# Double-buffered branch term in the merge phase, with the output phase's SBUF tensors reordered

A Trainium2 kernel in raw Bass, reviewed for correctness before it was run.

## The reference

~~~python
import jax
import jax.numpy as jnp
from jax import lax
import numpy as np
D_MODEL = 2048
BATCH = 1
SEQ = 512
DEPTH = 1
DEC_BATCH = 1
DEC_SEQ = 64
PAST_LEN = 128
CHUNK = 64
N_BRANCH = 3
BRANCH_W = 1024
POOL_WINDOWS = (2, 4, 8, 16)
N_POOL_GROUPS = 4
POOL_GROUP_W = BRANCH_W // N_POOL_GROUPS
POOL_STATE = 15
SB_HEADS = 8
SB_HEAD_DIM = BRANCH_W // SB_HEADS
SB_Q_BLOCK = 128
ML_HEADS = 4
ML_HEAD_DIM = BRANCH_W // ML_HEADS
F_BIAS_INIT = 3.0
RMS_EPS = 1e-6
NEG_BIG = -1e30
OFF_POOL = 0
OFF_SB_Q = OFF_POOL + BRANCH_W
OFF_SB_K = OFF_SB_Q + BRANCH_W
OFF_SB_V = OFF_SB_K + BRANCH_W
OFF_ML_Q = OFF_SB_V + BRANCH_W
OFF_ML_K = OFF_ML_Q + BRANCH_W
OFF_ML_V = OFF_ML_K + BRANCH_W
OFF_ML_O = OFF_ML_V + BRANCH_W
OFF_ML_I = OFF_ML_O + BRANCH_W
OFF_ML_F = OFF_ML_I + ML_HEADS
OFF_Z = OFF_ML_F + ML_HEADS
OFF_GATE = OFF_Z + N_BRANCH * BRANCH_W
IN_COLS = OFF_GATE + N_BRANCH * D_MODEL
kernel_name = "hybrid_pool_stickbreak_mlstm_stream_step"
def rmsnorm(x, g):
    xf = x.astype(jnp.float32)
    xf = xf * lax.rsqrt(jnp.mean(xf * xf, axis=-1, keepdims=True) + RMS_EPS)
    return (xf * g.astype(jnp.float32)).astype(x.dtype)
def pool_mixer(u, prev, pos0, w_pool, scale):
    b, t, c = u.shape
    full = jnp.concatenate([prev.astype(u.dtype), u], axis=1)
    cs = jnp.cumsum(jnp.concatenate([jnp.zeros((b, 1, c), jnp.float32), full.astype(jnp.float32)], axis=1), axis=1)
    pos = pos0 + jnp.arange(t, dtype=jnp.int32)
    base = POOL_STATE + 1
    outs = []
    for gi, w in enumerate(POOL_WINDOWS):
        lo, hi = gi * POOL_GROUP_W, (gi + 1) * POOL_GROUP_W
        wsum = cs[:, base:base + t, lo:hi] - cs[:, base - w:base - w + t, lo:hi]
        cnt = jnp.minimum(pos + 1, w).astype(jnp.float32)[None, :, None]
        pooled = wsum / cnt - u[:, :, lo:hi].astype(jnp.float32)
        outs.append(jnp.einsum('btc,cd->btd', pooled, w_pool[gi].astype(jnp.float32)))
    y = jnp.concatenate(outs, axis=-1) * scale.astype(jnp.float32)
    return y.astype(u.dtype), full[:, -POOL_STATE:]
def stick_breaking(q, k, v, q_pos0):
    b, tq, h, dh = q.shape
    scale = dh ** -0.5
    outs = []
    for start in range(0, tq, SB_Q_BLOCK):
        end = min(start + SB_Q_BLOCK, tq)
        kend = q_pos0 + end
        qb = q[:, start:end].astype(jnp.float32)
        kb = k[:, :kend].astype(jnp.float32)
        vb = v[:, :kend].astype(jnp.float32)
        z = jnp.einsum('bqhd,bkhd->bhqk', qb, kb) * scale
        qpos = q_pos0 + start + jnp.arange(end - start)
        kpos = jnp.arange(kend)
        valid = kpos[None, :] < qpos[:, None]
        log_1m = jnp.where(valid, jax.nn.log_sigmoid(-z), 0.0)
        after = lax.cumsum(log_1m, axis=3, reverse=True) - log_1m
        a = jnp.where(valid, jnp.exp(jax.nn.log_sigmoid(z) + after), 0.0)
        outs.append(jnp.einsum('bhqk,bkhd->bqhd', a, vb))
    return jnp.concatenate(outs, axis=1).astype(q.dtype)
def mlstm_chunkwise(q, k, v, i_pre, log_f, c0, n0, m0):
    b, t, h, dh = q.shape
    nc = -(-t // CHUNK)
    pad = nc * CHUNK - t
    f32 = jnp.float32
    def to_chunks(a, fill):
        a = a.astype(f32)
        a = jnp.pad(a, ((0, 0), (0, pad)) + ((0, 0),) * (a.ndim - 2), constant_values=fill)
        return a.reshape((b, nc, CHUNK) + a.shape[2:])
    qs = jnp.transpose(to_chunks(q, 0.0), (1, 0, 3, 2, 4))
    ks = jnp.transpose(to_chunks(k * (dh ** -0.5), 0.0), (1, 0, 3, 2, 4))
    vs = jnp.transpose(to_chunks(v, 0.0), (1, 0, 3, 2, 4))
    is_ = jnp.transpose(to_chunks(i_pre, NEG_BIG), (1, 0, 3, 2))
    fs = jnp.transpose(to_chunks(log_f, 0.0), (1, 0, 3, 2))
    causal = jnp.tril(jnp.ones((CHUNK, CHUNK), dtype=bool))
    def step(carry, inp):
        c, n, m = carry
        qc, kc, vc, ic, fc = inp
        bcum = jnp.cumsum(fc, axis=-1)
        d = bcum[..., :, None] - bcum[..., None, :] + ic[..., None, :]
        d = jnp.where(causal, d, -jnp.inf)
        g = bcum + m[..., None]
        m_t = jnp.maximum(g, jnp.max(d, axis=-1))
        w_intra = jnp.exp(d - m_t[..., None])
        w_inter = jnp.exp(g - m_t)
        s = jnp.einsum('bhld,bhsd->bhls', qc, kc) * w_intra
        num = jnp.einsum('bhls,bhsv->bhlv', s, vc) + w_inter[..., None] * jnp.einsum('bhlk,bhkv->bhlv', qc, c)
        den = jnp.sum(s, axis=-1) + w_inter * jnp.einsum('bhlk,bhk->bhl', qc, n)
        h_out = num / jnp.maximum(jnp.abs(den), jnp.exp(-m_t))[..., None]
        b_last = bcum[..., -1]
        m_new = m_t[..., -1]
        decay = jnp.exp(b_last + m - m_new)
        w_end = jnp.exp(b_last[..., None] - bcum + ic - m_new[..., None])
        c_new = decay[..., None, None] * c + jnp.einsum('bhs,bhsk,bhsv->bhkv', w_end, kc, vc)
        n_new = decay[..., None] * n + jnp.einsum('bhs,bhsk->bhk', w_end, kc)
        return (c_new, n_new, m_new), h_out
    (c_f, n_f, m_f), hs = lax.scan(step, (c0.astype(f32), n0.astype(f32), m0.astype(f32)), (qs, ks, vs, is_, fs))
    hs = jnp.transpose(hs, (1, 0, 3, 2, 4)).reshape(b, nc * CHUNK, h, dh)[:, :t]
    return hs, c_f, n_f, m_f
def trunk_layer(x, pos0, pool_prev, sb_k_past, sb_v_past, ml_c, ml_n, ml_m,
                g_pre, w_in, b_if, w_pool, pool_scale, ml_hnorm, w_branch, w_out, g_post):
    b, t, _ = x.shape
    f32 = jnp.float32
    xn = rmsnorm(x, g_pre)
    def cols(off, width):
        return jnp.einsum('btd,dc->btc', xn, w_in[:, off:off + width])
    pool_y, pool_new = pool_mixer(cols(OFF_POOL, BRANCH_W), pool_prev, pos0, w_pool, pool_scale)
    q_sb = cols(OFF_SB_Q, BRANCH_W).reshape(b, t, SB_HEADS, SB_HEAD_DIM)
    k_sb = cols(OFF_SB_K, BRANCH_W).reshape(b, t, SB_HEADS, SB_HEAD_DIM)
    v_sb = cols(OFF_SB_V, BRANCH_W).reshape(b, t, SB_HEADS, SB_HEAD_DIM)
    if sb_k_past is None:
        k_all, v_all = k_sb, v_sb
    else:
        k_all = jnp.concatenate([sb_k_past.astype(k_sb.dtype), k_sb], axis=1)
        v_all = jnp.concatenate([sb_v_past.astype(v_sb.dtype), v_sb], axis=1)
    sb_y = stick_breaking(q_sb, k_all, v_all, pos0).reshape(b, t, BRANCH_W)
    q_ml = cols(OFF_ML_Q, BRANCH_W).reshape(b, t, ML_HEADS, ML_HEAD_DIM)
    k_ml = cols(OFF_ML_K, BRANCH_W).reshape(b, t, ML_HEADS, ML_HEAD_DIM)
    v_ml = cols(OFF_ML_V, BRANCH_W).reshape(b, t, ML_HEADS, ML_HEAD_DIM)
    i_pre = cols(OFF_ML_I, ML_HEADS).astype(f32) + b_if[0].astype(f32)
    log_f = jax.nn.log_sigmoid(cols(OFF_ML_F, ML_HEADS).astype(f32) + b_if[1].astype(f32))
    h_ml, c_new, n_new, m_new = mlstm_chunkwise(q_ml, k_ml, v_ml, i_pre, log_f, ml_c, ml_n, ml_m)
    h_ml = h_ml * lax.rsqrt(jnp.mean(h_ml * h_ml, axis=-1, keepdims=True) + RMS_EPS)
    h_ml = h_ml * ml_hnorm.astype(f32).reshape(ML_HEADS, ML_HEAD_DIM)
    ml_y = (h_ml.reshape(b, t, BRANCH_W) * jax.nn.sigmoid(cols(OFF_ML_O, BRANCH_W).astype(f32))).astype(x.dtype)
    merged = None
    for bi, yb in enumerate((pool_y, sb_y, ml_y)):
        gated = yb * jax.nn.silu(cols(OFF_Z + bi * BRANCH_W, BRANCH_W))
        term = jax.nn.sigmoid(cols(OFF_GATE + bi * D_MODEL, D_MODEL)) * jnp.einsum('btw,wd->btd', gated, w_branch[bi])
        merged = term if merged is None else merged + term
    y = jnp.einsum('btd,de->bte', merged, w_out).astype(x.dtype)
    x_out = x + rmsnorm(y, g_post)
    return x_out, pool_new, k_sb, v_sb, c_new, n_new, m_new
def setup_inputs(seed: int = 0) -> dict:
    key = jax.random.key(seed)
    ks = jax.random.split(key, 20)
    nrm = jax.random.normal
    f32 = jnp.float32
    x_prompt = nrm(ks[0], (BATCH, SEQ, D_MODEL), f32)
    x_sample = nrm(ks[1], (DEC_BATCH, DEC_SEQ, D_MODEL), f32)
    cache_sb_k = nrm(ks[2], (DEPTH, DEC_BATCH, PAST_LEN, SB_HEADS, SB_HEAD_DIM), f32)
    cache_sb_v = nrm(ks[3], (DEPTH, DEC_BATCH, PAST_LEN, SB_HEADS, SB_HEAD_DIM), f32)
    state_pool = nrm(ks[4], (DEPTH, DEC_BATCH, POOL_STATE, BRANCH_W), f32)
    state_ml_c = 0.1 * nrm(ks[5], (DEPTH, DEC_BATCH, ML_HEADS, ML_HEAD_DIM, ML_HEAD_DIM), f32)
    state_ml_n = 0.1 * nrm(ks[6], (DEPTH, DEC_BATCH, ML_HEADS, ML_HEAD_DIM), f32)
    state_ml_m = 0.5 * nrm(ks[7], (DEPTH, DEC_BATCH, ML_HEADS), f32)
    g_pre = 1.0 + 0.05 * nrm(ks[8], (DEPTH, D_MODEL), f32)
    w_in = nrm(ks[9], (DEPTH, D_MODEL, IN_COLS), f32) * (D_MODEL ** -0.5)
    b_if = jnp.stack([0.1 * nrm(ks[10], (DEPTH, ML_HEADS), f32),
                      F_BIAS_INIT + 0.1 * nrm(ks[11], (DEPTH, ML_HEADS), f32)], axis=1)
    w_pool = nrm(ks[12], (DEPTH, N_POOL_GROUPS, POOL_GROUP_W, POOL_GROUP_W), f32) * (POOL_GROUP_W ** -0.5)
    pool_scale = 1.0 + 0.1 * nrm(ks[13], (DEPTH, BRANCH_W), f32)
    ml_hnorm = 1.0 + 0.05 * nrm(ks[14], (DEPTH, BRANCH_W), f32)
    w_branch = nrm(ks[15], (DEPTH, N_BRANCH, BRANCH_W, D_MODEL), f32) * (BRANCH_W ** -0.5)
    w_out = nrm(ks[16], (DEPTH, D_MODEL, D_MODEL), f32) * (D_MODEL ** -0.5)
    g_post = 1.0 + 0.05 * nrm(ks[17], (DEPTH, D_MODEL), f32)
    return {"x_prompt": x_prompt, "x_sample": x_sample,
            "cache_sb_k": cache_sb_k, "cache_sb_v": cache_sb_v, "state_pool": state_pool,
            "state_ml_c": state_ml_c, "state_ml_n": state_ml_n, "state_ml_m": state_ml_m,
            "g_pre": g_pre, "w_in": w_in, "b_if": b_if, "w_pool": w_pool, "pool_scale": pool_scale,
            "ml_hnorm": ml_hnorm, "w_branch": w_branch, "w_out": w_out, "g_post": g_post}
def reference(x_prompt, x_sample, cache_sb_k, cache_sb_v, state_pool, state_ml_c, state_ml_n, state_ml_m,
              g_pre, w_in, b_if, w_pool, pool_scale, ml_hnorm, w_branch, w_out, g_post):
    f32 = jnp.float32
    bp = x_prompt.shape[0]
    past_len = cache_sb_k.shape[2]
    xp, xs = x_prompt, x_sample
    pr = [[] for _ in range(6)]
    sa = [[] for _ in range(6)]
    for l in range(DEPTH):
        w = (g_pre[l], w_in[l], b_if[l], w_pool[l], pool_scale[l], ml_hnorm[l], w_branch[l], w_out[l], g_post[l])
        xp, *sp = trunk_layer(xp, 0, jnp.zeros((bp, POOL_STATE, BRANCH_W), xp.dtype), None, None,
                              jnp.zeros((bp, ML_HEADS, ML_HEAD_DIM, ML_HEAD_DIM), f32),
                              jnp.zeros((bp, ML_HEADS, ML_HEAD_DIM), f32),
                              jnp.zeros((bp, ML_HEADS), f32), *w)
        xs, *ss = trunk_layer(xs, past_len, state_pool[l], cache_sb_k[l], cache_sb_v[l],
                              state_ml_c[l], state_ml_n[l], state_ml_m[l], *w)
        for lst, a in zip(pr, sp):
            lst.append(a)
        for lst, a in zip(sa, ss):
            lst.append(a)
    p_pool, p_k, p_v, p_c, p_n, p_m = [jnp.stack(a, axis=0) for a in pr]
    s_pool, s_k, s_v, s_c, s_n, s_m = [jnp.stack(a, axis=0) for a in sa]
    return (xp, xs, p_k, p_v, p_pool, p_c, p_n, p_m, s_k, s_v, s_pool, s_c, s_n, s_m)
_drawn_inputs = setup_inputs
def setup_inputs(seed=0):
    import zlib
    import numpy as np
    out = dict(_drawn_inputs(seed))
    spreads = {}
    factors = {'cache_sb_k': 2.772, 'state_ml_n': 48.375, 'state_ml_m': 3.163, 'ml_hnorm': 3.575}
    for name, (base, spread) in spreads.items():
        noise = np.random.default_rng([zlib.crc32(name.encode()), seed]).standard_normal(out[name].shape)
        drawn = base * np.exp(spread * noise) if base else spread * noise
        out[name] = jnp.asarray(drawn.astype(out[name].dtype))
    for name, factor in factors.items():
        out[name] = (out[name] * factor).astype(out[name].dtype)
    return out
~~~

## The kernel before

This version failed with a data race:

~~~text
RaceCondition: Single-core race (core 0)
WRITE(term) without proper synchronization with prior op READ(term) which is DVE instruction #668, but this WRITE is only synchronized with DVE instructions through #667.
Prior Instruction I-6196 : DVE TensorTensor out=[dt.float32@merged_set:R[DVE_tmp_6203][[9216, 128], [1, 576]]] in=[dt.float32@merged_set:R[DVE_tmp_6203][[9216, 128], [1, 576]], dt.float32@term_set:[[576, 128], [1, 576]]] op=AluOpType.add  update:S[branch_done]++1
Current Instruction I-6207 : DVE TensorTensor wait:S[w_used]>=R[DVE_tmp_6174] out=[dt.float32@term_set:[[576, 128], [1, 576]]] in=[dt.float32@pp_set:[[2048, 128], [512, 2], [1, 288]], dt.float32@gsig_set+576:[[1152, 128], [1, 576]]] op=AluOpType.mult  update:S[psum_free0]++1
~~~

Parts that the change does not touch are left out, as marked.

~~~python
import concourse.bass as bass
from concourse import mybir
from contextlib import ExitStack
F32 = mybir.dt.float32
F32R = mybir.dt.float32r
ALU = mybir.AluOpType
ACT = mybir.ActivationFunctionType
AXX = mybir.AxisListType.X
P = 128
D = 2048
KD = D // P
W = 1024
KW = W // P
TP, TS = 512, 64
T = TP + TS
TH = T // 2
PAST = 128
SBH, DH = 8, 128
MLH, MDH = 4, 256
MC = MDH // P
PG = 4
WINDOWS = (2, 4, 8, 16)
PST = 15
EPS = 1e-6
NBR = 3
OFF_POOL, OFF_SQ, OFF_SK, OFF_SV = 0, W, 2 * W, 3 * W
OFF_MQ, OFF_MK, OFF_MV, OFF_MO, OFF_MI = 4 * W, 5 * W, 6 * W, 7 * W, 8 * W
OFF_Z = OFF_MI + 2 * MLH
OFF_G = OFF_Z + NBR * W
NT = TP // P
NB = NT + 1
UW = 2 * (PST + 1) + T
HK = 8
RAW, RING = 2, 4
POOL_IT, POOL_HALVES, POOL_TILES = PG, 8, 4
SB_IT, SB_HALVES, SB_TILES = SBH, 8, 4
ML_IT, ML_HALVES, ML_TILES = MLH, 20, 10
MG_IT, MG_HALVES, MG_TILES = NBR * 4, 12, 8
OUT_IT, OUT_HALVES, OUT_TILES = KD // 2, 4, 2
H_POOL, T_POOL = 2, 1
H_SB, T_SB = H_POOL + POOL_IT * POOL_HALVES, T_POOL + POOL_IT * POOL_TILES
H_ML, T_ML = H_SB + SB_IT * SB_HALVES, T_SB + SB_IT * SB_TILES
H_MG, T_MG = H_ML + ML_IT * ML_HALVES, T_ML + ML_IT * ML_TILES
H_OUT, T_OUT = H_MG + MG_IT * MG_HALVES, T_MG + MG_IT * MG_TILES
SB_BLOCKS = [(0, 0, 512, 0), (1, 512, 384, 128), (3, 896, 128, 384), (2, 1024, 256, 256),
             ("past", 1280, 64, TP), (4, 1344, 64, TP)]
SB_W = 1408
ML_BLOCKS = [(0, 0, 512, 0), (1, 512, 384, 128), (3, 896, 128, 384), (2, 1024, 256, 256),
             (4, 1280, 64, TP)]
ML_W = 1344
TOKEN0 = [0, 128, 256, 384, T - P]
EM_MAX = 45.0
DEN_MIN = 1e-14
VECTORS = 5
GATE_LOADS = 4
# ... lines 56 to 77 left out
def hybrid_layer(nc, x_prompt, x_sample, cache_sb_k, cache_sb_v, state_pool, state_ml_c, state_ml_n,
# ... lines 79 to 100 left out
    gated_dram = nc.dram_tensor("gated_scratch", (2 * NBR * KW * P, T), F32R, kind="Internal").ap()
    rows_dram = nc.dram_tensor("rows_scratch", (2, MLH * T), F32, kind="Internal").ap()
    gated_v = gated_dram.rearrange("(s k p) t -> p s k t", s=2, p=P)
    ctx = ExitStack()
    with ctx:
        def sb(name, shape, dt=F32, where=ctx):
            return where.enter_context(nc.sbuf_tensor(name, shape, dt))
        def sem(name):
            return ctx.enter_context(nc.semaphore(name))
        x_hi = sb("x_hi", [P, KD, T], F32R)
        x_lo = sb("x_lo", [P, KD, T], F32R)
        raw = sb("raw", [P, RAW, HK, P])
        w_hi = sb("w_hi", [P, RING, HK, P], F32R)
        w_lo = sb("w_lo", [P, RING, HK, P], F32R)
        ident = sb("ident", [P, P])
        ones = sb("ones", [P, P])
        negones = sb("negones", [P, P])
        negtri = sb("negtri", [P, P])
        small = sb("small", [P, 24])
        hnorm = sb("hnorm", [P, KW])
        pscale = sb("pscale", [P, KW])
        with ExitStack() as e:
            xt = sb("xt", [P, NB, D], where=e)
            gpre_b = sb("gpre_b", [P, D], where=e)
            junk = sb("junk", [P, D], where=e)
        with ExitStack() as e:
            G = sb("G", [P, MLH, T], where=e)
            EM = sb("EM", [P, MLH, T], where=e)
            wi = sb("wi", [P, MLH, TS], where=e)
            acol = sb("acol", [P, NB, MLH], where=e)
            wend = sb("wend", [P, MLH, NB], where=e)
            m0b = sb("m0b", [P, MLH], where=e)
            decay = sb("decay", [P, MLH], where=e)
            n0 = sb("n0", [P, MLH * MC], where=e)
            sig = sb("sig", [P, T], where=e)
            silu = sb("silu", [P, 2, T], where=e)
            gated = sb("gated", [P, T], where=e)
            g_hi = sb("g_hi", [P, T], F32R, where=e)
            g_lo = sb("g_lo", [P, T], F32R, where=e)
            with ExitStack() as e2:
                U = sb("U", [P, 2, UW], where=e2)
                sums = sb("sums", [P, 2, UW], where=e2)
                pooled = sb("pooled", [P, 2, T], where=e2)
                first = sb("first", [P, PST + 1], where=e2)
                inv_cnt = sb("inv_cnt", [P, PST + 1], where=e2)
                wp = sb("wp", [P, 1, 2, 2 * P], where=e2)
                spool = sb("spool", [PST, W], where=e2)
                pool_row = sb("pool_row", [PST, 4 * P], where=e2)
                state_row = sb("state_row", [P, KW, PST + 1], where=e2)
                if_rows = sb("if_rows", [2 * MLH, T], where=e2)
                softp = sb("softp", [2 * MLH, T], where=e2)
                lf = sb("lf", [2 * MLH, T], where=e2)
                fsel = sb("fsel", [MLH, T], where=e2)
                fcum = sb("fcum", [MLH, T], where=e2)
                arow = sb("arow", [MLH, T], where=e2)
                grow = sb("grow", [MLH, T], where=e2)
                frow = sb("frow", [MLH, T], where=e2)
            mask = sb("mask", [P, SB_W], where=e)
            XA = sb("XA", [P, SB_W], where=e)
            XB = sb("XB", [P, SB_W], where=e)
            qT = sb("qT", [P, MC, T], where=e)
            kT = sb("kT", [P, MC, T], where=e)
            vT = sb("vT", [P, MC, T], where=e)
            with ExitStack() as e2:
                XC = sb("XC", [P, SB_W], where=e2)
                k_tok = sb("k_tok", [P, (NB + 1) * P], where=e2)
                v_tok = sb("v_tok", [P, NB * P], where=e2)
                past_k = sb("past_k", [P, P], where=e2)
                past_v = sb("past_v", [P, P], where=e2)
            with ExitStack() as e2:
                mk_tok = sb("mk_tok", [P, NB, MDH], where=e2)
                mv_tok = sb("mv_tok", [P, NB, MDH + 1], where=e2)
                c0 = sb("c0", [P, MC, MDH], where=e2)
                og = sb("og", [P, MC, T], where=e2)
                num = sb("num", [P, MC, T], where=e2)
                den = sb("den", [P, T], where=e2)
                qw = sb("qw", [P, MC, TS], where=e2)
                n0b = sb("n0b", [P, MC, P], where=e2)
                n_out = sb("n_out", [P, 2, MLH * MC], where=e2)
        with ExitStack() as e:
            gt_hi = sb("gt_hi", [P, KW, T], F32R, where=e)
            gt_lo = sb("gt_lo", [P, KW, T], F32R, where=e)
            merged = sb("merged", [P, KD, T], where=e)
            gsig = sb("gsig", [P, 2, T], where=e)
            term = sb("term", [P, T], where=e)
        with ExitStack() as e:
            x_again = sb("x_again", [P, NB, D], where=e)
            y_tok = sb("y_tok", [P, NB, D], where=e)
            gpost_b = sb("gpost_b", [P, D], where=e)
            yT = sb("yT", [P, T], where=e)
            ysq = sb("ysq", [P, NB, P], where=e)
            ysums = sb("ysums", [P, NB, KD], where=e)
        ROWS = 2 * MLH
        ss_x, rs_x = small[:, 0:NB], small[:, NB:2 * NB]
        ss_y, rs_y = small[:, 10:10 + NB], small[:, 15:15 + NB]
        bif, m0row = small[0:ROWS, 20:21], small[0:MLH, 21:22]
        pp = ctx.enter_context(nc.psum_tensor("pp", [P, 4, 512], F32))
        M = ctx.enter_context(nc.psum_tensor("M", [P, 4 * 512], F32))
        def pair(t):
            return pp[:, 2 * (t.base % 2):2 * (t.base % 2) + 2, 0:TH]
        def two(ap):
            return ap.rearrange("p (b t) -> p b t", b=2)
        def evacuated(eng, t):
            eng.wait_ge(psum_free[t.base % 2], t.count(2))
        w_loaded = [sem(f"w_loaded{r}") for r in range(RAW)]
        w_hi_ready, w_lo_ready, w_used = sem("w_hi_ready"), sem("w_lo_ready"), sem("w_used")
        psum_free = [sem("psum_free0"), sem("psum_free1")]
        dve_steps, act_steps, pool_steps = sem("dve_steps"), sem("act_steps"), sem("pool_steps")
        x_loaded = [sem(f"x_loaded{m}") for m in range(NB)]
        vectors_loaded, consts_ready, small_cleared = sem("vectors_loaded"), sem("consts_ready"), sem("small_cleared")
        sq_done, ms_ready, root_x_ready = sem("sq_done"), sem("ms_ready"), sem("root_x_ready")
        xs_ready, xtr_done, xhi_done, xlo_done = sem("xs_ready"), sem("xtr_done"), sem("xhi_done"), sem("xlo_done")
        pool_turns, states_out = sem("pool_turns"), sem("states_out")
        sig_ready, dabs_ready = sem("sig_ready"), sem("dabs_ready")
        g_ready, ghi_ready, glo_ready, g_stored = sem("g_ready"), sem("ghi_ready"), sem("glo_ready"), sem("g_stored")
        spool_loaded, sptr_done, sptr_copied = sem("spool_loaded"), sem("sptr_done"), sem("sptr_copied")
        wp_loaded, pooled_ready, wpool_done = sem("wp_loaded"), sem("pooled_ready"), sem("wpool_done")
        urow_copied, urow_stored = sem("urow_copied"), sem("urow_stored")
        past_k_loaded, past_v_loaded = sem("past_k_loaded"), sem("past_v_loaded")
        ktr_done, ktok_ready, k_stored = sem("ktr_done"), sem("ktok_ready"), sem("k_stored")
        z_done, zs_ready, soft_ready = sem("z_done"), sem("zs_ready"), sem("soft_ready")
        L_ready, Lm_ready, after_done = sem("L_ready"), sem("Lm_ready"), sem("after_done")
        vtok_ready, v_stored, s_ready = sem("vtok_ready"), sem("v_stored"), sem("s_ready")
        a_ready, am_ready, av_done = sem("a_ready"), sem("am_ready"), sem("av_done")
        gate_dve, gate_act, gate_pe, fsel_loaded = sem("gate_dve"), sem("gate_act"), sem("gate_pe"), sem("fsel_loaded")
        gate_loads, m_stored, rows_stored = sem("gate_loads"), sem("m_stored"), sem("rows_stored")
        c0_loaded, mktr_done, mktok_ready, kw_ready = sem("c0_loaded"), sem("mktr_done"), sem("mktok_ready"), sem("kw_ready")
        D_ready, W_ready, Wm_ready = sem("D_ready"), sem("W_ready"), sem("Wm_ready")
        scores_done, sw_ready, mvtr_done, mvtok_ready = sem("scores_done"), sem("sw_ready"), sem("mvtr_done"), sem("mvtok_ready")
        num_done, num_ready, squares_ready = sem("num_done"), sem("num_ready"), sem("squares_ready")
        dmax_ready, dsq_ready, ssq_done, ssq_read, root_ready = sem("dmax_ready"), sem("dsq_ready"), sem("ssq_done"), sem("ssq_read"), sem("root_ready")
        state_done, state_ready, state_stored, n_stored = sem("state_done"), sem("state_ready"), sem("state_stored"), sem("n_stored")
        gt_loaded, merged_zero, branch_done = sem("gt_loaded"), sem("merged_zero"), sem("branch_done")
        mhi_ready, mlo_ready, late_loads = sem("mhi_ready"), sem("mlo_ready"), sem("late_loads")
        ytr_done, yg_ready, ysq_done = sem("ytr_done"), sem("yg_ready"), sem("ysq_done")
        yms_ready, root_y_ready, yout_ready, y_stored = sem("yms_ready"), sem("root_y_ready"), sem("yout_ready"), sem("y_stored")
        block = ctx.enter_context(nc.Block())
        @block.sync
        def _(sp):
            def load(n, src):
                if n.base >= RAW:
                    sp.wait_ge(w_lo_ready, n.value(1 - RAW))
                slot = n.base % RAW
                sp.dma_start(raw[:, slot, :, :], src).then_inc(w_loaded[slot], 16)
            def load_tile(n, col):
                load(n, w_in_v[:, 0:HK, bass.ds(col, P)])
                load(n + 1, w_in_v[:, HK:2 * HK, bass.ds(col, P)])
            for m in range(NT):
                sp.dma_start(xt[:, m, :], xp_v[:, m, :]).then_inc(x_loaded[m], 16)
            sp.dma_start(xt[0:TS, NT, :], x_sample[0, :, :]).then_inc(x_loaded[NT], 16)
            load_tile(At(0), OFF_MI)
            with sp.Fori(0, POOL_IT) as g:
                n = At(H_POOL, g, POOL_HALVES)
                for c, off in enumerate([OFF_POOL, OFF_POOL + P, OFF_Z, OFF_Z + P]):
                    load_tile(n + 2 * c, g * (2 * P) + off)
            with sp.Fori(0, SB_IT) as h:
                n = At(H_SB, h, SB_HALVES)
                for c, off in enumerate([OFF_SK, OFF_SQ, OFF_SV, OFF_Z + W]):
                    load_tile(n + 2 * c, h * P + off)
            with sp.Fori(0, ML_IT) as h:
                n = At(H_ML, h, ML_HALVES)
                for c, off in enumerate([OFF_MQ, OFF_MK, OFF_MV, OFF_MO, OFF_Z + 2 * W]):
                    for j in range(MC):
                        load_tile(n + (2 * MC * c + 2 * j), h * MDH + (off + j * P))
            with sp.Fori(0, NBR) as b:
                with sp.Fori(0, 4) as dd:
                    n = At(H_MG, b * 4 + dd, MG_HALVES)
                    for j in (0, 2):
# ... lines 269 to 285 left out
        def _(pe):
            def half(n, t, xh, xl, k0, opens, closes):
                pe.wait_ge(w_lo_ready, n.value(1))
                if opens and t.base >= 2:
                    evacuated(pe, t + (-2))
                slot, out = n.base % RING, pair(t)
                for k in range(HK):
                    for s, (ws, xs) in enumerate(((w_hi, xh), (w_hi, xl), (w_lo, xh))):
# ... lines 294 to 487 left out
        def _(act):
# ... lines 489 to 498 left out
            def sigmoid_for_dve(n_last, t):
                act.wait_ge(w_used, n_last.value(1))
                nc.scalar.activation(two(sig[:, :]), pair(t), ACT.Sigmoid).then_inc(sig_ready, 1)
            def gated_hi(k):
                act.wait_ge(g_ready, k)
# ... lines 504 to 590 left out
            with act.Fori(0, ML_IT) as i:
# ... lines 592 to 598 left out
                act.wait_ge(w_used, (n + 13).value(1))
                nc.scalar.activation(two(og[:, 0, :]), pair(t + 6), ACT.Sigmoid).then_inc(psum_free[(t + 6).base % 2], 1)
                split2(n + 16)
                act.wait_ge(w_used, (n + 15).value(1))
                nc.scalar.activation(two(og[:, 1, :]), pair(t + 7), ACT.Sigmoid).then_inc(psum_free[(t + 7).base % 2], 1)
                act.wait_ge(num_ready, i + 1)
                nc.scalar.activation(den[:, :], den[:, :], ACT.Abs).then_inc(dabs_ready, 1)
# ... lines 606 to 619 left out
            def merge_tiles(it, is_last):
                n, t = At(H_MG, it, MG_HALVES), At(T_MG, it, MG_TILES)
                for j in (0, 2):
                    for c in range(2):
                        split2(n + (3 * j + 2 + 2 * c))
                        evacuated(act, t + (2 * j + c - 2))
                        act.wait_ge(w_used, (n + (3 * j + 2 * c + 1)).value(1))
                        nc.scalar.activation(two(gsig[:, c, :]), pair(t + (2 * j + c)), ACT.Sigmoid
                                             ).then_inc(psum_free[(t + c).base % 2], 1)
                    split2(n + (3 * j + 6))
                    if is_last and j == 2:
                        act.wait_ge(branch_done, NBR * KD - 2)
                        merged_hi(0, KD - 2)
            def merged_hi(k0, k1):
# ... lines 634 to 638 left out
            merge_tiles(MG_IT - 1, True)
            act.wait_ge(branch_done, NBR * KD)
            merged_hi(KD - 2, KD)
            def squares(nr, is_first):
# ... lines 643 to 665 left out
        def _(dve):
# ... lines 667 to 674 left out
            def read_tile(out, n_last, t, scale=None):
                dve.wait_ge(w_used, n_last.value(1))
                if scale is None:
                    i = nc.vector.tensor_copy(two(out), pair(t))
                else:
                    i = nc.vector.tensor_scalar(two(out), pair(t), scale, None, ALU.mult)
                i.then_inc(psum_free[t.base % 2], 1)
            def silu_tile(out, t, k):
                dve.wait_ge(sig_ready, k)
                nc.vector.tensor_tensor(two(out), pair(t), two(sig[:, :]), ALU.mult).then_inc(psum_free[t.base % 2], 1)
            def gated_lo(k):
                dve.wait_ge(ghi_ready, k)
# ... lines 687 to 691 left out
            def mean_square(m):
                dve.wait_ge(sq_done, m + 1)
                nc.vector.tensor_scalar(ss_x[:, m:m + 1], ss_x[:, m:m + 1], 1.0 / D, EPS, ALU.mult, ALU.add
                                        ).then_inc(ms_ready, 1)
            def normalise(m):
# ... lines 697 to 701 left out
                nc.vector.scalar_tensor_tensor(xt[0:rows, m, :], xt[0:rows, m, :], rs_x[0:rows, m:m + 1],
                                               gpre_b[0:rows, :], ALU.mult, ALU.mult).then_inc(xs_ready, 1)
            def x_parts(m):
                rows = P if m < NT else TS
# ... lines 706 to 730 left out
            dve.wait_ge(w_used, 2)
            nc.vector.tensor_scalar(two(if_rows[:, :]), pair(At(0))[0:ROWS], bif, None, ALU.add
                                    ).then_inc(psum_free[0], 1)
            steps.begin(0, 3)
# ... lines 735 to 744 left out
            def gate_rows(step):
# ... lines 746 to 753 left out
                for a, b in ((0, TP), (TP, T)):
                    last = nc.vector.tensor_tensor_scan(fcum[:, a:b], arow[:, a:b], fsel[:, a:b], 0.0, ALU.mult, ALU.add)
                steps.link(last)
                steps.link(nc.vector.tensor_tensor(arow[:, :], if_rows[0:MLH, :], fcum[:, :], ALU.subtract))
# ... lines 758 to 760 left out
                steps.end(1)
                nc.vector.tensor_tensor(frow[:, :], fcum[:, :], grow[:, :], ALU.add).then_inc(gate_dve, 1)
            for g in range(POOL_IT):
                n, t = At(H_POOL + g * POOL_HALVES), At(T_POOL + g * POOL_TILES)
                w = WINDOWS[g]
                for c in range(2):
                    split2(n + (2 * c + 2))
                    dve.wait_ge(w_used, (n + (2 * c + 1)).value(1))
                    src, u = pair(t + c), U[:, c, :]
                    a, b = PST + 1, PST + 1 + TP + PST + 1
                    nc.vector.tensor_copy(u[:, a:a + TH], src[:, 0, :])
# ... lines 772 to 777 left out
                    for s in range(w.bit_length() - 1):
                        lo += 1 << s
                        dst = sums[:, at, :]
                        steps.link(nc.vector.tensor_tensor(dst[:, lo:UW], src[:, lo:UW], src[:, lo - (1 << s):UW - (1 << s)], ALU.add))
                        src, at = dst, 1 - at
                    steps.link(nc.vector.tensor_tensor(first[:, 0:w], src[:, a:a + w], inv_cnt[:, 0:w], ALU.mult))
                    steps.end(1)
                    nc.vector.tensor_tensor(pooled[:, c, 0:w], first[:, 0:w], u[:, a:a + w], ALU.subtract)
                    nc.vector.scalar_tensor_tensor(pooled[:, c, w:TP], src[:, a + w:a + TP], 1.0 / w, u[:, a + w:a + TP],
                                                   ALU.mult, ALU.subtract)
                    nc.vector.scalar_tensor_tensor(pooled[:, c, TP:T], src[:, b:b + TS], 1.0 / w, u[:, b:b + TS],
                                                   ALU.mult, ALU.subtract).then_inc(pooled_ready, 1)
                    if g == 0:
                        gate_rows(c)
# ... lines 792 to 797 left out
                for c in range(2):
# ... lines 799 to 802 left out
                    mixed = M[:, 1024 * c:1024 * (c + 1)].rearrange("p (b t) -> p b t", b=2)[:, :, 0:TH]
                    nc.vector.scalar_tensor_tensor(two(gated[:, :]), mixed, pscale[:, 2 * g + c:2 * g + c + 1],
                                                   two(silu[:, c, :]), ALU.mult, ALU.mult).then_inc(g_ready, 1)
                    gated_lo(2 * g + c + 1)
                if g:
# ... lines 808 to 811 left out
            def gate_head(k):
                dve.wait_ge(av_done, k - 8)
                nc.vector.tensor_tensor(gated[:, 0:TP], M[:, 1536:2048], silu[:, 0, 0:TP], ALU.mult)
                nc.vector.tensor_tensor(gated[:, TP:T], M[:, 1024:1024 + TS], silu[:, 0, TP:T], ALU.mult
                                        ).then_inc(g_ready, 1)
                gated_lo(k)
            def head(i, is_first):
# ... lines 819 to 836 left out
                dve.wait_ge(soft_ready, i + 1)
                nc.vector.scalar_tensor_tensor(XC[:, :], XA[:, :], 0.0, XB[:, :], ALU.max, ALU.add).then_inc(L_ready, 1)
                split2(n + 8)
                silu_tile(silu[:, 0, :], t + 3, i + 9)
# ... lines 841 to 843 left out
                nc.vector.tensor_copy(v_tok[:, :], M[:, SB_W:SB_W + NB * P]).then_inc(vtok_ready, 1)
                steps.link(nc.vector.tensor_tensor(XA[:, :], M[:, 0:SB_W], XA[:, :], ALU.add))
                nc.vector.tensor_scalar(XA[:, :], XA[:, :], 0.0, None, ALU.min).then_inc(s_ready, 1)
            def gate_columns():
# ... lines 848 to 872 left out
            with dve.Fori(0, ML_IT) as i:
# ... lines 874 to 883 left out
                split2(n + 6)
                read_tile(kT[:, 0, :], n + 5, t + 2)
                split2(n + 8)
                read_tile(kT[:, 1, :], n + 7, t + 3)
                split2(n + 10)
                read_tile(vT[:, 0, :], n + 9, t + 4)
                dve.wait_ge(mktr_done, i + 1)
                nc.vector.tensor_copy(mk_tok[:, :, :].rearrange("p j d -> p (j d)"), M[:, 0:NB * MDH]).then_inc(mktok_ready, 1)
                dve.wait_ge(mktok_ready, i + 1)
                for kb in range(NB):
                    last = nc.vector.tensor_scalar(mk_tok[:, kb, :], mk_tok[:, kb, :], wend[:, bass.ds(i, 1), kb],
                                                   MDH ** -0.5, ALU.mult, ALU.mult)
                last.then_inc(kw_ready, 1)
                for c in range(MC):
                    nc.vector.tensor_tensor(qw[:, c, :], qT[:, c, TP:T], wi[:, bass.ds(i, 1), :], ALU.mult)
                    nc.vector.tensor_scalar(n0b[:, c, :], ones[:, :], n0[:, bass.ds(i * MC + c, 1)], None, ALU.mult)
                split2(n + 12)
                read_tile(vT[:, 1, :], n + 11, t + 5)
                dve.wait_ge(scores_done, i + 1)
                dve.wait_ge(Wm_ready, i + 1)
                dve.wait_ge(states_out, i + 1)
                nc.vector.tensor_tensor(XB[:, 0:ML_W], M[:, 0:ML_W], XA[:, 0:ML_W], ALU.mult).then_inc(sw_ready, 1)
                split2(n + 14)
                dve.wait_ge(mvtr_done, i + 1)
                nc.vector.tensor_copy(mv_tok[:, :, 0:MDH], M[:, 0:NB * MDH].rearrange("p (j d) -> p j d", j=NB)
                                      ).then_inc(mvtok_ready, 1)
                split2(n + 16)
                dve.wait_ge(num_done, i + 1)
                nc.vector.tensor_copy(num[:, :, 0:TP], M[:, 0:2 * TP].rearrange("p (c t) -> p c t", c=MC))
                nc.vector.tensor_copy(num[:, :, TP:T], M[:, 1536:1536 + MC * TS].rearrange("p (c t) -> p c t", c=MC))
                nc.vector.tensor_copy(den[:, 0:TP], M[:, 1024:1536])
                nc.vector.tensor_copy(den[:, TP:T], M[:, 1536 + MC * TS:1536 + (MC + 1) * TS]).then_inc(num_ready, 1)
                split2(n + 18)
                dve.wait_ge(dabs_ready, i + 1)
                nc.vector.scalar_tensor_tensor(den[:, :], den[:, :], DEN_MIN, EM[:, bass.ds(i, 1), :].rearrange("p a t -> p (a t)"),
                                               ALU.max, ALU.max).then_inc(dmax_ready, 1)
                silu_tile(silu[:, 0, :], t + 8, i * 2 + 17)
                evacuated(dve, t + 8)
                steps.link(nc.vector.tensor_tensor(silu[:, 0, :], silu[:, 0, :], og[:, 0, :], ALU.mult))
                dve.wait_ge(ssq_done, i + 1)
                dve.wait_ge(dsq_ready, i + 1)
                nc.vector.scalar_tensor_tensor(two(den[:, :]), M[:, 0:1024].rearrange("p (b t) -> p b t", b=2)[:, :, 0:TH],
                                               1.0 / MDH, two(den[:, :]), ALU.mult, ALU.add).then_inc(ssq_read, 1)
                split2(n + 20)
                dve.wait_ge(root_ready, i + 1)
                steps.link(nc.vector.reciprocal(den[:, :], den[:, :]))
                silu_tile(silu[:, 1, :], t + 9, i * 2 + 18)
                evacuated(dve, t + 9)
                steps.link(nc.vector.tensor_tensor(silu[:, 1, :], silu[:, 1, :], og[:, 1, :], ALU.mult))
                for c in range(MC):
                    steps.link(nc.vector.tensor_tensor(num[:, c, :], num[:, c, :], den[:, :], ALU.mult))
                    nc.vector.scalar_tensor_tensor(gated[:, :], num[:, c, :], hnorm[:, bass.ds(i * MC + c, 1)],
                                                   silu[:, c, :], ALU.mult, ALU.mult).then_inc(g_ready, 1)
                    gated_lo(i * 2 + (17 + c))
                dve.wait_ge(state_done, i + 1)
                new = M[:, :].rearrange("p (s c v) -> p s c v", s=2, c=MC)
                nc.vector.tensor_copy(XB[:, 0:MC * MDH].rearrange("p (c v) -> p c v", c=MC), new[:, 0, :, 0:MDH])
                nc.vector.tensor_copy(n_out[:, 0, bass.ds(i * MC, MC)], new[:, 0, :, MDH:MDH + 1].rearrange("p c v -> p (c v)"))
                steps.link(nc.vector.tensor_scalar(n0b[:, 0, 0:MC], n0[:, bass.ds(i * MC, MC)], decay[:, bass.ds(i, 1)], None, ALU.mult))
                steps.link(nc.vector.tensor_tensor(n_out[:, 1, bass.ds(i * MC, MC)], new[:, 1, :, MDH:MDH + 1].rearrange("p c v -> p (c v)"),
                                                   n0b[:, 0, 0:MC], ALU.add))
                nc.vector.scalar_tensor_tensor(XB[:, MC * MDH:2 * MC * MDH].rearrange("p (c v) -> p c v", c=MC), c0[:, :, :],
                                               decay[:, bass.ds(i, 1)], new[:, 1, :, 0:MDH], ALU.mult, ALU.add
                                               ).then_inc(state_ready, 1)
            steps.end(ML_IT)
            def merge_tiles(it, dd, is_last):
                n, t = At(H_MG, it, MG_HALVES), At(T_MG, it, MG_TILES)
                for j in (0, 2):
                    for s in (2, 4, 6):
                        split2(n + (3 * j + s))
                    for c in range(2):
                        if is_last and j == 2:
                            merged_lo(*((0, KD // 2 + 1), (KD // 2 + 1, KD - 2))[c])
                        evacuated(dve, t + (2 * j + c))
                        dve.wait_ge(w_used, (n + (3 * j + 4 + c)).value(1))
                        nc.vector.tensor_tensor(two(term[:, :]), pair(t + (2 * j + 2 + c)), two(gsig[:, c, :]), ALU.mult
                                                ).then_inc(psum_free[(t + c).base % 2], 1)
                        evacuated(dve, t + (2 * j + 2 + c))
                        m = merged[:, bass.ds(dd * 4 + (j + c), 1), :].rearrange("p a t -> p (a t)")
                        nc.vector.tensor_tensor(m, m, term[:, :], ALU.add).then_inc(branch_done, 1)
            def merged_lo(k0, k1):
                for k in range(k0, k1):
                    dve.wait_ge(mhi_ready, k + 1)
                    nc.vector.tensor_tensor(x_lo[:, k, :], merged[:, k, :], x_hi[:, k, :].bitcast(F32), ALU.subtract
                                            ).then_inc(mlo_ready, 1)
            dve.wait_ge(merged_zero, 1)
            with dve.Fori(0, NBR - 1) as b:
                with dve.Fori(0, 4) as dd:
                    merge_tiles(b * 4 + dd, dd, False)
            with dve.Fori(0, 3) as dd:
                merge_tiles(dd + 4 * (NBR - 1), dd, False)
            merge_tiles(MG_IT - 1, 3, True)
            merged_lo(KD - 2, KD)
            steps.begin(0, 1)
            steps.link(nc.vector.memset(ysums[:, :, :], 1.0))
            steps.end(1)
            def read_y(nr):
                if not (isinstance(nr.i, int) and nr.base == 0):
                    dve.wait_ge(ytr_done, nr.value())
                read_tile(yT[:, :], At(H_OUT + 2 * nr.base + 1, nr.i, 2 * nr.per), At(T_OUT + nr.base, nr.i, nr.per))
            def scale_y(nr):
                dve.wait_ge(ytr_done, nr.value(1))
                for m in range(NB):
                    rows = P if m < NT else TS
                    at = 1024 * (nr.base % 2) + P * m
                    cols = bass.ds(nr.value() * P, P)
                    last = nc.vector.tensor_tensor(y_tok[0:rows, m, cols], M[0:rows, at:at + P], gpost_b[0:rows, cols],
                                                   ALU.mult)
                last.then_inc(yg_ready, 1)
            split2(At(H_OUT + 2))
            read_y(At(0))
            split2(At(H_OUT + 4))
            dve.wait_ge(late_loads, 16 * 3)
            scale_y(At(0))
            read_y(At(1))
            with dve.Fori(0, OUT_IT - 2) as d:
                n, nr = At(H_OUT + 6, d, OUT_HALVES), At(1, d, OUT_TILES)
                for j in range(2):
                    split2(n + 2 * j)
                    scale_y(nr + j)
                    read_y(nr + (j + 1))
            split2(At(H_OUT + 2 * KD - 2))
            for nr in range(KD - 3, KD):
                scale_y(At(nr))
                if nr < KD - 1:
                    read_y(At(nr + 1))
            dve.wait_ge(ysq_done, KD)
            steps.begin(0, 2)
            steps.link(nc.vector.tensor_reduce(ss_y, ysums[:, :, :], AXX, ALU.add))
            nc.vector.tensor_scalar(ss_y, ss_y, 1.0 / D, EPS, ALU.mult, ALU.add).then_inc(yms_ready, 1)
            dve.wait_ge(root_y_ready, 1)
            steps.link(nc.vector.reciprocal(rs_y, rs_y))
            steps.end(1)
            for m in range(NB):
                rows = P if m < NT else TS
                nc.vector.scalar_tensor_tensor(y_tok[0:rows, m, :], y_tok[0:rows, m, :], rs_y[0:rows, m:m + 1],
                                               x_again[0:rows, m, :], ALU.mult, ALU.add).then_inc(yout_ready, 1)
        @block.gpsimd
        def _(pool):
            steps = Steps(pool, pool_steps)
            def own_wait():
                pool.sem_inc(pool_turns, 1)
            pool.sem_inc(states_out, 1)
            vectors = [(gpre_b[:, :], g_pre[0, :].partition_broadcast(P)),
                       (hnorm[:, :], ml_hnorm.rearrange("a (k p) -> p (a k)", p=P)),
                       (pscale[:, :], pool_scale.rearrange("a (k p) -> p (a k)", p=P)),
                       (bif, b_if.rearrange("a r h -> (r h) a")),
                       (m0row, state_ml_m.rearrange("a b h -> h (a b)"))]
            assert len(vectors) == VECTORS
            for dst, src in vectors:
                pool.dma_start(dst, src, allow_slow_non_contiguous=True).then_inc(vectors_loaded, 16)
            steps.begin(0, 2)
            steps.link(nc.gpsimd.memset(ident[:, :], 0.0))
            nc.gpsimd.affine_select(ident[:, :], ident[:, :], pattern=[[-1, P]], compare_op=ALU.not_equal, fill=1.0,
                                    base=0, channel_multiplier=1).then_inc(consts_ready, 1)
# ... lines 1039 to 1091 left out
            def head(i, is_first):
# ... lines 1093 to 1103 left out
                pool.wait_ge(L_ready, i + 1)
                nc.gpsimd.tensor_tensor(XC[:, :], XC[:, :], mask[:, :], ALU.mult).then_inc(Lm_ready, 1)
                pool.wait_ge(a_ready, i + 1)
                nc.gpsimd.tensor_tensor(XB[:, :], XB[:, :], mask[:, :], ALU.mult).then_inc(am_ready, 1)
                pool.dma_start(pv_v[:, :, bass.ds(i * P, P)], v_tok[:, P:NB * P].rearrange("p (m d) -> p m d", m=NT)
                               ).then_inc(v_stored, 16)
# ... lines 1110 to 1118 left out
            with pool.Fori(0, ML_IT) as i:
                pool.wait_ge(state_ready, i + 1)
                pool.dma_start(c0[:, :, :], c0_v[:, i, :, :]).then_inc(c0_loaded, 16)
                pool.wait_ge(W_ready, i + 1)
                nc.gpsimd.tensor_tensor(XA[:, 0:ML_W], XA[:, 0:ML_W], mask[:, 0:ML_W], ALU.mult).then_inc(Wm_ready, 1)
                store_gated(i * 2 + 17, i * 2 + 16)
                store_gated(i * 2 + 18, i * 2 + 17)
# ... lines 1126 to 1137 left out
            nc.gpsimd.memset(merged[:, :, :], 0.0).then_inc(merged_zero, 1)
            pool.dma_start(gpost_b[:, :], g_post[0, :].partition_broadcast(P)).then_inc(late_loads, 16)
            with pool.Fori(0, NBR) as b:
                pool.wait_ge(w_used, b * (4 * MG_HALVES) + H_MG)
# ... lines 1142 to 1146 left out
_INS = ["x_prompt", "x_sample", "cache_sb_k", "cache_sb_v", "state_pool", "state_ml_c", "state_ml_n", "state_ml_m",
        "g_pre", "w_in", "b_if", "w_pool", "pool_scale", "ml_hnorm", "w_branch", "w_out", "g_post"]
_OUTS = [(1, TP, D), (1, TS, D), (1, 1, TP, SBH, DH), (1, 1, TP, SBH, DH), (1, 1, PST, W), (1, 1, MLH, MDH, MDH),
         (1, 1, MLH, MDH), (1, 1, MLH), (1, 1, TS, SBH, DH), (1, 1, TS, SBH, DH), (1, 1, PST, W),
         (1, 1, MLH, MDH, MDH), (1, 1, MLH, MDH), (1, 1, MLH)]
def kernel(**inputs):
# ... lines 1153 to 1158 left out
    for name in _INS:
        a = _np.ascontiguousarray(inputs[name])
        arrays[f"in_{name}_dram"] = a
        args.append(nc.dram_tensor(f"in_{name}_dram", a.shape, _mybir.dt.from_np(a.dtype), kind="ExternalInput").ap())
    for i, shape in enumerate(_OUTS):
        args.append(nc.dram_tensor(f"out_{i}_dram", shape, _mybir.dt.float32, kind="ExternalOutput").ap())
# ... lines 1165 to 1168 left out
~~~

## The change

The merge phase multiplies each branch projection by its sigmoid gate into `term` and adds it to `merged`. Giving `term` one half per column `c` lets the product of one column be written without waiting for the add of the other column. `term` grows by 576 words per partition, and `gpost_b` is loaded while the merge is still running. `gpost_b` therefore moves to the end of the output phase's allocation, clear of the larger merge tensors.

~~~diff
--- before.py
+++ after.py
@@ -181,16 +181,16 @@
             gt_hi = sb("gt_hi", [P, KW, T], F32R, where=e)
             gt_lo = sb("gt_lo", [P, KW, T], F32R, where=e)
             merged = sb("merged", [P, KD, T], where=e)
             gsig = sb("gsig", [P, 2, T], where=e)
-            term = sb("term", [P, T], where=e)
+            term = sb("term", [P, 2, T], where=e)
         with ExitStack() as e:
             x_again = sb("x_again", [P, NB, D], where=e)
             y_tok = sb("y_tok", [P, NB, D], where=e)
-            gpost_b = sb("gpost_b", [P, D], where=e)
             yT = sb("yT", [P, T], where=e)
             ysq = sb("ysq", [P, NB, P], where=e)
             ysums = sb("ysums", [P, NB, KD], where=e)
+            gpost_b = sb("gpost_b", [P, D], where=e)
         ROWS = 2 * MLH
         ss_x, rs_x = small[:, 0:NB], small[:, NB:2 * NB]
         ss_y, rs_y = small[:, 10:10 + NB], small[:, 15:15 + NB]
         bif, m0row = small[0:ROWS, 20:21], small[0:MLH, 21:22]
@@ -955,13 +955,13 @@
                         if is_last and j == 2:
                             merged_lo(*((0, KD // 2 + 1), (KD // 2 + 1, KD - 2))[c])
                         evacuated(dve, t + (2 * j + c))
                         dve.wait_ge(w_used, (n + (3 * j + 4 + c)).value(1))
-                        nc.vector.tensor_tensor(two(term[:, :]), pair(t + (2 * j + 2 + c)), two(gsig[:, c, :]), ALU.mult
+                        nc.vector.tensor_tensor(two(term[:, c, :]), pair(t + (2 * j + 2 + c)), two(gsig[:, c, :]), ALU.mult
                                                 ).then_inc(psum_free[(t + c).base % 2], 1)
                         evacuated(dve, t + (2 * j + 2 + c))
                         m = merged[:, bass.ds(dd * 4 + (j + c), 1), :].rearrange("p a t -> p (a t)")
-                        nc.vector.tensor_tensor(m, m, term[:, :], ALU.add).then_inc(branch_done, 1)
+                        nc.vector.tensor_tensor(m, m, term[:, c, :], ALU.add).then_inc(branch_done, 1)
             def merged_lo(k0, k1):
                 for k in range(k0, k1):
                     dve.wait_ge(mhi_ready, k + 1)
                     nc.vector.tensor_tensor(x_lo[:, k, :], merged[:, k, :], x_hi[:, k, :].bitcast(F32), ALU.subtract
~~~

## The check

The check is the build for the chip, then a run in the instruction-level simulator with its race detector on. The run must end, and the outputs must be finite and agree with the reference within bounds. The ways it can end:

A. it passes
B. a data race: two accesses to the same memory (SBUF, PSUM or DRAM) that nothing orders, a PSUM bank conflict among them
C. a semaphore race: a wait that different increments can meet, or an increment or clear that is not ordered with a wait and can change what the wait sees
D. deadlock or hang: instructions wait on each other for ever, whether the build finds the cycle, the simulator stops, or the run times out
E. NaN or inf turns up in an output or on the way
F. wrong values: finite, but they differ from the reference by more than the check allows
G. a read of memory that was never written or still holds another tile's data, or an access out of bounds
H. the build refuses the kernel: no space, an operand or instruction that the hardware rules do not allow, or a check of the builder such as low-precision accumulation
I. the chip stops the program with an error

## The review, before the run

**The reported race.** With T_MG = 89, `t.base` is odd. The failing write bumps `psum_free0` and reads `gsig_set+576`, so it is the c=1 product. It overwrote `term` while the c=0 add (#668) was unordered, because the last self-wait covered only the c=0 product (#667).

**Same-engine order after the change.** DVE issues mult0, add0, mult1, add1, then mult0' and mult1' for the next `j`.
- Before each add, `evacuated(dve, t + (2 * j + 2 + c))` waits for that column's product. This orders the add's read of `term`.
- mult0' rewrites `term[:, 0]`, last read by add0. The wait before add1 covers mult1, which is later than add0 in DVE order.
- mult1' rewrites `term[:, 1]`, last read by add1. The wait before add0' covers mult0', which is later than add1.
- The chain is the same across `j`, `dd`, `b` and the peeled last iteration. Two halves are enough.

**`psum_free` counts.** On each parity ACT's gate tile and DVE's branch tile alternate. ACT waits for tile `t+2j+c-2` before its sigmoid, and DVE waits for tile `t+2j+c` before its product. Each count therefore has one possible last incrementer. The same waits protect the rewrite of `gsig[:, c]`.

**SBUF overlay, fp32 words per partition from the phase base.**
- Merge: `gt_hi` 0–4608, `gt_lo` to 9216, `merged` to 18432, `gsig` to 19584, `term` to 20736 (before: 20160).
- Output: `x_again` 0–10240, `y_tok` to 20480, `yT` to 21056, `ysq` to 21696, `ysums` to 21776, `gpost_b` to 23824.
- In the old order `gpost_b` began at 20480 and the larger `term` would have run into it during its early DMA. At 21776 it clears every merge tensor.
- Against the mLSTM phase, `gpost_b` now covers part of `den`, plus `qw`, `n0b` and `n_out`. All of these lay under its old range too. Words above 22528 hold no earlier tensor.

**New overlaps.**
- `term[:, 1]` lies over the end of `og` and the start of `num`. DVE's last `og` reads are closed by `steps.link`. Its last `num` reads are closed through `g_ready` and `ghi_ready`. ACT's squares of `num` should precede `ssq_done`, which DVE waited on.
- `yT` covers the tail of `term[:, 1]`, and `y_tok` covers the rest of `term`. Before either is written, `merged_lo(KD - 2, KD)` waits on `mhi_ready`. ACT raises that only after `branch_done` reaches 48, so every add has completed.
- `ysq` and `ysums` lie over old `num` and `den`, many waits later.

**Space.** The persistent tensors take about 29224 words and the largest phase is still 23824, or 212192 bytes. That fits the roughly 208 KiB which the Trainium skill's SBUF page calls usable. The reorder leaves the total unchanged.

**Shapes.** `term[:, c, :]` is [128, 576] with a Python `c`, so `two(...)` and the add match their operands. The product is written in full before it is read. The arithmetic is unchanged.

**Last merge iteration.** 46 adds precede the last `j`, matching `NBR * KD - 2`. ACT rewrites `x_hi` only after waiting for the last gate halves. No cycle appears with DVE's `mhi_ready` waits.

**Output phase.** `read_y` waits for the earlier transposes before rewriting `yT`. `scale_y` reads M at 1024·parity, so neighbouring tiles use different bank pairs. Splits run from `H_OUT+2` to `H_OUT+30`, and the last merge trip supplies `H_OUT`. `late_loads` at 48 matches three DMAs, assuming the left-out code loads `x_again` in two.

**Least trusted place.** The DVE count of about 668 fits the first merge iteration, so the old run never reached the later branches or the output phase. The `x_again` loads must follow the reads of `gt_hi`, `gt_lo` and `merged[:, 0:2]`, and the lines holding that wait are not shown. Neither are ACT's output-phase squares of M.

Chances: A 0.81, B 0.09, C 0.02, D 0.02, E 0.01, F 0.03, G 0.01, H 0.01, I 0.00.

Forecast: A.

## The result

The version passed the check.

## Why

**The reported race is closed.** In DVE order a column pair runs product 0, add 0, product 1, add 1. The old product 1 overwrote the whole of `term`, which add 0 read. Its own waits were `evacuated(dve, t + (2 * j + c))`, met by ACT's sigmoid, and one on `w_used`. Neither speaks of add 0. The tool text agrees: the write is synchronised only "through #667", and the prior read is the add, #668. Product 1 now writes `term[:, 1, :]`, which add 0 does not touch.

**Two halves are enough.** Half 0 is next written at the following `j` or trip. Before that, `evacuated(dve, t + (2 * j + 2 + c))` at c=1 waits for product 1, which stands after add 0 in DVE order. Half 1 is last read by add 1. Before it is rewritten, the same line at c=0 of the next pair waits for the next product 0, which stands after add 1. The wait that protects each add's read of its own product thus also covers the add before it. Without that wait ahead of the add, the add's read of its own product would lose its order (not run).

**The larger `term` had to be kept off `gpost_b`.** In fp32 words from the phase base, `gsig` ends at 19584, so `term` ends at 20736 instead of 20160. `x_again` and `y_tok` end at 20480, where `gpost_b` used to start. Growing `term` alone would have put its last 256 words on `gpost_b`. The pool queue issues that load right after `merged_zero`, and the only DVE wait shown for it, `dve.wait_ge(late_loads, 16 * 3)`, comes after the merge. A race between load and product would be expected (not run). With `gpost_b` last it starts at 21776, above every merge tensor.

**What took the start of the old `gpost_b` range is written late.** `yT` now starts at 20480 and lies on the tail of `term[:, 1]`. DVE writes it only after `merged_lo(KD - 2, KD)`. That waits on `mhi_ready`, raised for the last two slices after `act.wait_ge(branch_done, NBR * KD)`, so all 48 adds have finished.

**Memory from the phase before.** `term[:, 1]` lies at 20160–20736, over the end of `og` and the start of `num`. The reads of `og` are closed by `steps.link`. The last reads of `num` come before `g_ready`, and `gated_lo` waits on `ghi_ready`, which follows it.

**Space and counts.** The output phase still totals 23824 words. No increment or wait was added or removed, so the `psum_free` and `branch_done` counts are those of the code before.

**Not settled.** The pass shows that the whole change holds; neither half of it was run alone. What orders the `x_again` loads after the reads of `gt_hi`, `gt_lo` and the low part of `merged` stands in left-out lines, so the pass is the only evidence there.

## On a chip

The Trainium skill's VectorE page says that two consecutive DVE operations with no semaphore between them can read stale data on trn2. By the code, each product and the add that reads it are separated by an `evacuated` wait, so that hazard is covered here. Whether F32R products on a chip stay within the check's bounds is open; nothing shown bears on it.

## The review in hindsight

The forecast was right. The step that decided it is "The wait before add1 covers mult1, which is later than add0 in DVE order", together with its twin for half 1. It shows that two halves suffice and reads the detector's "through #667" as order by position in the DVE stream. The second decisive step is the word count that puts the old `gpost_b` at 20480 and the new `term` end at 20736. It explains why the reorder belongs to the fix.

One step is weaker than it sounds: "The DVE count of about 668 fits the first merge iteration". No DVE instructions were counted, and the lines that emit many of them are left out. The same conclusion follows from the code, if the run stops at the first race: the unordered pair, add 0 and then product 1, already occurs in the first trip. The forecast does not depend on it.

## What to carry to other kernels

When a scratch buffer is split into halves to end a write-after-read race, find for each half the wait between its last reader and its next writer, across the wrap to the next trip as well. When a tensor grows in memory that later phases reuse, recompute the offsets and look for anything of the next phase that is loaded early into the new range. A DMA issued ahead of its phase needs a range that no live tensor of the current phase covers.
